# A change to a kernel

A Trainium2 kernel in raw Bass. Each change is traced through the code before it is run; then its result is given, and at the end why.

## The inputs

From the reference program:

~~~python
D_MODEL = 2048
BATCH = 1
SEQ = 256
DEPTH = 1
CHUNK = 64
QUERY_BLOCK = 128
SB_HEADS = 8
SB_HEAD_DIM = 128
MLA_HEADS = 8
MLA_NOPE_DIM = 128
MLA_ROPE_DIM = 64
MLA_V_DIM = 128
MLA_Q_RANK = 768
MLA_KV_RANK = 512
N_BRANCHES = 2
D_FF = -(-8 * D_MODEL // (3 * 256)) * 256
ROPE_THETA = 10000.0
NORM_EPS = 1e-6
NEG_INF = -1e30
SB_WIDTH = SB_HEADS * SB_HEAD_DIM
MLA_QK_DIM = MLA_NOPE_DIM + MLA_ROPE_DIM
IN_WIDTHS = [SB_WIDTH, SB_WIDTH, SB_WIDTH, MLA_Q_RANK, MLA_KV_RANK, MLA_ROPE_DIM, N_BRANCHES * D_MODEL]
D_IN = int(sum(IN_WIDTHS))
IN_OFFSETS = [int(o) for o in np.cumsum(IN_WIDTHS)[:-1]]
DEPTH_2 = 2
GRID_W = 64
N_MIXERS = 2
BLOCK_Q = 128
CHUNK_2 = 128
RMS_EPS = 1e-6
LN_EPS = 1e-5
A_HEADS = 16
A_KV_HEADS = 4
A_HEAD_DIM = D_MODEL // A_HEADS
A_GROUP = A_HEADS // A_KV_HEADS
A_WIDTH = A_HEADS * A_HEAD_DIM
A_KV_WIDTH = A_KV_HEADS * A_HEAD_DIM
A_IN = 2 * A_WIDTH + 2 * A_KV_WIDTH
R_HEADS = 8
R_QK_DIM = D_MODEL // R_HEADS
R_V_DIM = 2 * R_QK_DIM
def setup_inputs(seed=0):
    out = dict(first_inputs(seed))
    for name, value in second_inputs(seed + 1).items():
        if name != "x":
            out[name + "_2"] = value
    return out
def setup_inputs(seed=0):
    import zlib
    import numpy as np
    out = dict(_drawn_inputs(seed))
    spreads = {}
    factors = {'q_norm': 2.935, 'attn_q_gain_2': 8.0, 'attn_k_gain_2': 8.0}
    for name, (base, spread) in spreads.items():
        noise = np.random.default_rng([zlib.crc32(name.encode()), seed]).standard_normal(out[name].shape)
        drawn = base * np.exp(spread * noise) if base else spread * noise
        out[name] = __import__('jax').numpy.asarray(drawn.astype(out[name].dtype))
    for name, factor in factors.items():
        out[name] = (out[name] * factor).astype(out[name].dtype)
    return out
~~~

## The kernel

This version passes the check below. Parts that the changes do not touch are left out, as marked.

~~~python
from contextlib import ExitStack
import numpy as np
import concourse.bass as bass
from concourse import mybir
F32, F32R, I32 = mybir.dt.float32, mybir.dt.float32r, mybir.dt.int32
ALU = mybir.AluOpType
ACT = mybir.ActivationFunctionType
AX = mybir.AxisListType
ds = bass.ds
P = 128
T = 2
TOK = T * P
D = 2048
DK = D // P
SB_H, HD = 8, 128
MLA_H, ROPE, QK_DIM = 8, 64, 192
# ... lines 17 to 26 left out
R = 4
UE = 1024
CW = 512
UNITS = {}
# ... lines 31 to 34 left out
    UNITS[_name] = _n
    _n += _u
N_UNITS = _n
# ... lines 38 to 40 left out
def at_least(eng, sem, value):
    if not (isinstance(value, int) and value <= 0):
        eng.wait_ge(sem, value)
def repeat(eng, n, body, own=None, last=False):
    if own:
        own.enter()
    body(0)
    if own:
        own.measured()
    end = n - 1 if last else n
    if end > 1:
        with eng.Fori(1, end) as i:
            if own:
                own.at(i)
            body(i)
    if last:
        if own:
            own.at(n - 1)
        body(n - 1)
    if own:
        own.leave(n)
class Own:
    def __init__(self, eng, sem):
        self.eng, self.sem = eng, sem
        self.base, self.k, self.i, self.per = 0, 0, 0, 0
    def mark(self, instruction):
        instruction.then_inc(self.sem, 1)
        self.k += 1
# ... lines 69 to 86 left out
def slot_of(base, i, per):
    return base % R, base // R + i * (per // R), base + i * per
def build(nc, x, xT, positions, g_pre, w_in, b_gate, g_lat, w_uq, w_ukv, w_o_sb, w_o_mla, w_out, g_post_mix,
# ... lines 90 to 93 left out
    with ExitStack() as ctx:
# ... lines 95 to 97 left out
        def place(name, shape, dt, offset):
            n = 4
            for s in shape[1:]:
                n *= s
            assert offset + n <= lo_end + size, (name, offset + n - lo_end, size)
            return nc.alloc_sbuf_tensor_at(name, shape, dt, offset=offset)
        def put(name, shape, dt):
            t = place(name, shape, dt, top[0])
            n = 4
            for s in shape[1:]:
                n *= s
            top[0] += -(-n // 32) * 32
            return t
        raw = put("raw", [P, R, UE], F32)
        whi = put("whi", [P, R, UE], F32R)
        wlo = put("wlo", [P, R, UE], F32R)
# ... lines 114 to 117 left out
        ident = put("ident", [P, P], F32)
# ... lines 119 to 124 left out
        gffn_c = put("gffn_c", [P, DK], F32)
        glat_c = put("glat_c", [P, 10], F32)
        cos_m = put("cos_m", [P, T, ROPE], F32)
        sin_m = put("sin_m", [P, T, ROPE], F32)
        r1 = put("r1", [P, 2], F32)
        rlat = put("rlat", [P, 4], F32)
        r2 = put("r2", [P, 2], F32)
        ssum = put("ssum", [P, 16], F32)
# ... lines 133 to 139 stand in the diff
        rs_h = put("rs_h", [P, 16], F32)
        nmax = put("nmax", [P, 4, 2], F32)
        psum_ = put("psum_", [P, 4, 2], F32)
        prec = put("prec", [P, 4, 2], F32)
        stats = put("stats", [P, 2, 4, 6], F32)
        mv = put("mv", [P, 2, 2], F32)
        lg = put("lg", [P, 16], F32)
        h0 = -(-top[0] // 512) * 512
        h = place("h", [P, T, D], F32, h0)
        K = 1024
# ... lines 150 to 164 left out
        W = h0 + 86 * K
# ... lines 166 to 188 left out
        osh1 = place("osh1", [P, 4, TOK], F32R, h0 + 40 * K)
        osl1 = place("osl1", [P, 4, TOK], F32R, h0 + 44 * K)
        gbc1 = place("gbc1", [P, D], F32, W)
        tmp1 = place("tmp1", [P, D], F32, W + 8 * K)
        actT = place("actT", [P, 44, TOK], F32, h0 + 16 * K)
        osh2 = place("osh2", [P, 4, TOK], F32R, h0 + 60 * K)
        osl2 = place("osl2", [P, 4, TOK], F32R, h0 + 64 * K)
        gbc2 = place("gbc2", [P, D], F32, h0 + 68 * K)
        tmp2 = place("tmp2", [P, D], F32, h0 + 76 * K)
# ... lines 198 to 200 left out
        osh3 = place("osh3", [P, 4, TOK], F32R, h0 + 56 * K)
        osl3 = place("osl3", [P, 4, TOK], F32R, h0 + 60 * K)
# ... lines 203 to 225 left out
        rgT = place("rgT", [P, 32, TOK], F32, h0 + 76 * K)
        rt = place("rt", [P, CW], F32, h0 + 108 * K)
# ... lines 228 to 233 stand in the diff
        whole = [acc[:].rearrange("p a b c -> p (a b c)"), aux[:].rearrange("p a c -> p (a c)")]
        names = {}
        def sem(name):
            if name not in names:
                names[name] = ctx.enter_context(nc.semaphore(name))
            return names[name]
        landed = [sem(f"weights_landed{s}") for s in range(R)]
        hi_done, lo_done, used = sem("hi_done"), sem("lo_done"), sem("unit_used")
        consts, act_own, dve_own = sem("consts"), sem("act_own"), sem("dve_own")
        block = ctx.enter_context(nc.Block())
        @block.sync
        def _(sp):
            def load(base, i, per, src, width):
                slot, turn, n = slot_of(base, i, per)
# ... lines 248 to 252 left out
                sp.dma_start(dst, src).then_inc(landed[slot], 16)
# ... lines 254 to 257 left out
            def rows(name, n_kt, w):
                def body(i):
                    for k in range(2):
                        for half in range(2):
                            load(UNITS[name] + 2 * k + half, i, 4,
                                 w[ds(i * 2 * P + k * P, P), half * UE:(half + 1) * UE], UE)
                repeat(sp, n_kt // 2, body)
# ... lines 265 to 281 left out
            def up(i):
# ... lines 283 to 288 left out
            rows("aout", DK, a_w_out)
            def ret(i):
                cols = [i * CW, i * CW + 2048, i * 1024 + 4096, i * 1024 + 4608, i * 1024 + 8192, i * 1024 + 8704]
                for c, col in enumerate(cols):
                    chunk(UNITS["ret"] + 8 * c, i, 48, r_w_in, 8, col)
            repeat(sp, 4, ret)
# ... lines 295 to 301 stand in the diff
        def _(pool):
            def bring(name, pairs):
# ... lines 304 to 306 left out
            bring("consts", [(ident[:], c_ident), (gffn_c[:], g_ffn), (glat_c[:], g_lat),
                             (pos_i[:], positions), (invf[:], c_invf.partition_broadcast(P))])
            bring("masks", [(mask_raw[:, 0:P], c_ntri), (mask_raw[:, P:2 * P], c_nones),
                            (mask_raw[:, 2 * P:5 * P], c_mask_sb), (mask_raw[:, 5 * P:9 * P], c_mask_mla)])
# ... lines 311 to 331 stand in the diff
                              (dist[:, 0], c_dist_f.rearrange("(t p) n -> p t n", p=P)),
                              (dist[:, 1], c_dist_b.rearrange("(t p) n -> p t n", p=P)),
# ... lines 334 to 346 stand in the diff
                pe.matmul(dst, lh, rh, start=start, stop=False, skip_group_check=True)
                pe.matmul(dst, lh, rl, start=False, stop=False, skip_group_check=True)
                return pe.matmul(dst, ll, rh, start=False, stop=stop, skip_group_check=True)
            def unit(base, i, per, pair, kt0, restart=None, sh=xh, sl=xl, width=CW):
                slot, turn, n = slot_of(base, i, per)
                pe.wait_ge(lo_done, n + 1)
                for k in range(2):
                    for t in range(T):
                        tok = slice(t * P, (t + 1) * P)
# ... lines 356 to 358 left out
                last.then_inc(used, 1)
            def turn_blocks(src, blocks, bank0=0):
                for b in range(blocks):
                    for t in range(T):
# ... lines 363 to 392 stand in the diff
                        pe.wait_ge(sem(name + "_stage"), i * 4 + k + 3)
                        for half in range(2):
                            slot, turn, n = slot_of(UNITS[name] + 4 + 2 * k + half, i, 8)
                            pe.wait_ge(lo_done, n + 1)
                            for c in range(2):
                                for t in range(T):
                                    tok = slice(t * P, (t + 1) * P)
                                    cols = slice(c * CW, (c + 1) * CW)
                                    buf = (k + 2) % 4
# ... lines 402 to 410 stand in the diff
                at_least(pe, sem(name + "_cpA"), c)
                at_least(pe, sem(name + "_cpD"), c)
# ... lines 413 to 493 left out
            for c in range(4):
# ... lines 495 to 500 left out
                for u in range(2):
                    slot, turn, n = slot_of(UNITS["ukv"] + 2 * c + u, 0, 4)
                    pe.wait_ge(lo_done, n + 1)
                    for k in range(2):
                        for t in range(T):
                            tok = slice(t * P, (t + 1) * P)
# ... lines 507 to 563 left out
            def mla_logits(n, hh):
# ... lines 565 to 568 left out
                for t in range(T):
                    tok, keys = slice(t * P, (t + 1) * P), slice(0, (t + 1) * P)
                    cols = slice(t * TOK, t * TOK + (t + 1) * P)
# ... lines 572 to 614 left out
            def mix(i):
                for u in range(8):
                    if u % 4 == 0:
# ... lines 618 to 620 left out
                        at_least(pe, sem(f"mix_free{u // 4}"), i)
                    unit(UNITS["mix"] + u, i, 8, u // 4, 2 * u, MLA_H, yTh, yTl)
                    if u == 3 and not (isinstance(i, int) and i == 0):
                        mix_turn(i - 1)
            repeat(pe, 4, mix)
            def mix_turned():
# ... lines 627 to 655 stand in the diff
            def up_turn(j):
                pe.wait_ge(sem("up_dve"), j + 1)
                at_least(pe, sem("up_cpA"), j)
# ... lines 659 to 661 left out
            def up(i):
                first = isinstance(i, int) and i == 0
                at_least(pe, sem("up_act"), i)
                for u in range(4 if first else 0, 16):
                    if first and u in (4, 6):
                        pe.wait_ge(sem("ffn_xlo"), u // 2 + 5)
                    if u == 8:
                        at_least(pe, sem("up_dve"), i)
                    unit(UNITS["up"] + u, i, 16, u // 8, 2 * (u % 8))
                    if u == 3 and not (isinstance(i, int) and i == 0):
                        up_turn(i - 1)
            repeat(pe, 11, up)
            def up_turned():
# ... lines 675 to 681 stand in the diff
                at_least(pe, sem("a_cpA"), c)
                at_least(pe, sem("a_cpD"), c)
# ... lines 684 to 703 left out
            def ag_logits(n, e, kv):
                pe.wait_ge(sem("ag_q"), n + 1)
                at_least(pe, sem("ag_exp"), n - 1)
                for t in range(T):
                    tok = slice(t * P, (t + 1) * P)
# ... lines 709 to 719 left out
            def ag_values(n, kv):
                pe.wait_ge(sem("ag_pl"), n + 1)
                at_least(pe, sem("ag_o"), n)
                for t in range(T):
                    tok = slice(t * P, (t + 1) * P)
# ... lines 725 to 762 left out
            def ag_free(half):
# ... lines 764 to 769 left out
            def ag_turned():
                pe.wait_ge(sem("ag_exp"), 16)
# ... lines 772 to 778 stand in the diff
                at_least(pe, sem("r_qlo"), 2 * n)
                turn_blocks(s1, 4).then_inc(sem("r_ctr"), 1)
# ... lines 781 to 789 left out
            def r_out(i, hh):
                pe.wait_ge(sem("r_pl"), i * 2 + hh + 1)
                pe.wait_ge(sem("r_evD"), i * 6 + hh + 3)
                for t in range(T):
                    tok = slice(t * P, (t + 1) * P)
# ... lines 795 to 801 left out
            def ret(i):
# ... lines 803 to 829 left out
            def r_free(half):
                pe.wait_ge(sem("r_evA"), 23 + half)
                pe.wait_ge(sem("r_evD"), 23 + half)
# ... lines 833 to 840 left out
        def _(act):
            own = Own(act, act_own)
            A = nc.scalar.activation
            def split(base, i, per):
                slot, turn, n = slot_of(base + R, i, per)
# ... lines 846 to 853 stand in the diff
                    act.wait_ge(used, i * 8 + UNITS[name] + 2 * kt0 - 6)
                else:
                    act.wait_ge(used, UNITS[name] - 8)
                A(sh[:, kt0 % 4], src[:, kt] if isinstance(kt, int) else src[:, ds(kt, 1)].squeeze(1),
                      ACT.Copy).then_inc(sem(name + "_sthi"), 1)
            def rows(name, n_kt, src, sh, turned):
                base = UNITS[name]
                turned()
                for u in range(4):
                    split(base + u, 0, 4)
                for kt in (4, 5):
                    stage(name, src, sh, kt)
                def body(i, more=True):
                    for k in range(4):
                        for half in range(2):
                            split(base + 4 + 2 * k + half, i, 8)
                        if more or k < 2:
                            stage(name, src, sh, 6 + k, i)
                repeat(act, (n_kt - 4) // 4 - 1, body)
                body((n_kt - 4) // 4 - 1, more=False)
# ... lines 874 to 883 left out
            def x_hi(k):
                if k in pieces:
                    act.wait_ge(sem(f"x_in{pieces.index(k)}"), 16)
                A(xh[:, k], xT_raw[:, k], ACT.Copy, scale=gpre_c[:, k:k + 1]).then_inc(sem("x_hi"), 1)
# ... lines 888 to 903 left out
                act.wait_ge(sem(name + "_tr"), c + 1)
# ... lines 905 to 944 left out
            def lat_hi(blocks):
                for b in blocks:
                    act.wait_ge(sem("lat_tr"), b // 2 + 1)
                    A(latTh[:, b], aux[:, b // 2 % 4, (b % 2) * TOK:(b % 2 + 1) * TOK], ACT.Copy,
                      scale=glat_c[:, b:b + 1]).then_inc(sem("lat_hi"), 1)
# ... lines 950 to 1047 left out
            def mla_stage(n, hh, i):
                at_least(act, sem("mla_v"), n - 1)
                A(mqh[:, hh, 0], at(qnT, n), ACT.Copy)
                half = slice(hh * ROPE, (hh + 1) * ROPE)
# ... lines 1052 to 1109 left out
            def mix_turned():
# ... lines 1111 to 1114 left out
            def bank_ready(name, end, b):
                if b < 7:
                    act.wait_ge(sem("bank_done"), BANKED[name] + b + 1)
                else:
                    act.wait_ge(used, end)
            def squares(name, end, b):
                bank_ready(name, end, b)
                if b >= 4:
                    act.wait_ge(sem("ss_banks"), BANKED[name] // 7 * 8 + b - 3)
                A((s0, s1)[b % 4 // 2][:, b % 2], banks[b], ACT.Square,
                  accum_out=ssum[:, b:b + 1]).then_inc(sem("ss_banks"), 1)
            def hi_of_tile(name, t, b, gain=None):
                act.wait_ge(sem(name + "_tr"), 4 * t + b + 1)
                src, dst = banks[4 * t + b], xh[:, 4 * b:4 * b + 4, t * P:(t + 1) * P]
                if gain is None:
                    last = A(dst, src.rearrange("p (k n) -> p k n", k=4), ACT.Copy)
                else:
# ... lines 1132 to 1152 stand in the diff
                    act.wait_ge(sem("ss_ffn") if t else sem("ss_banks"), 2 if t else 8)
                    for half in range(2):
                        A((s0, s1)[half][:].rearrange("p a b -> p (a b)"), h[:, t, half * 1024:(half + 1) * 1024], ACT.Square,
                          accum_out=ssum[:, 8 + 2 * t + half:9 + 2 * t + half]).then_inc(sem("ss_ffn"), 1)
# ... lines 1157 to 1159 left out
            def up(i):
                for u in range(16):
# ... lines 1162 to 1169 left out
                    if u == 7:
                        if isinstance(i, int) and i == 0:
                            act.wait_ge(sem("dve_stage"), DVE_STAGE["r2"])
                        act.wait_ge(used, i * 16 + UNITS["up"] + 8)
                        for t in range(T):
                            last = A(s0[:, t], acc[:, 0, t], ACT.Silu, scale=r2[:, t:t + 1])
                        last.then_inc(sem("up_act"), 1)
            repeat(act, 11, up, last=True)
            def up_turned():
                up_cp(10)
# ... lines 1180 to 1186 stand in the diff
                A(s0[:, 0], acc[:, pair, 0], ACT.Copy).then_inc(sem("a_evA"), 1)
            def a_sq(c):
# ... lines 1189 to 1203 left out
            for c in range(4, 6):
# ... lines 1205 to 1210 left out
                else:
                    act.wait_ge(used, UNITS["aqkv"] + 48)
# ... lines 1213 to 1216 left out
            def ag_exp(n, e):
                act.wait_ge(sem("ag_max"), n + 1)
                at_least(act, sem("ag_ptr"), n - 1)
                for t in range(T):
                    last = A(ap_[:, e % 2, t], aux[:, e % 2, t * TOK:(t + 1) * TOK], ACT.Exp,
                             bias=nmax[:, e, t:t + 1], accum_out=psum_[:, e, t:t + 1])
# ... lines 1223 to 1230 left out
            def ag_silu(g, pair):
                act.wait_ge(used, g * 8 + UNITS["ag"] + 8)
# ... lines 1233 to 1267 left out
            repeat(act, 2, ag, last=True)
            ag_silu(3, 1)
            def ag_turned():
                ag_cp(3, aux[:, 0])
# ... lines 1272 to 1278 stand in the diff
                A(lg[:], lg[:], ACT.Ln, scale=-1.0, bias=1.0).then_inc(sem("act_stage"), 1)
            def r_ev(i, c):
                act.wait_ge(used, i * 48 + 8 * (c + 1) + UNITS["ret"])
                if c == 0:
                    A(s0[:, 0], acc[:, 0, 0], ACT.Copy).then_inc(sem("r_evA"), 1)
                elif c == 1:
                    at_least(act, sem("r_rot"), i * 2 + 1)
                    A(s0[:, 0], acc[:, 1, 0], ACT.Copy, scale=R_QK ** -0.5).then_inc(sem("r_evA"), 1)
# ... lines 1287 to 1307 left out
            def ret(i):
# ... lines 1309 to 1332 left out
            repeat(act, 4, ret, last=True)
            def r_turned():
                r_gcp(7)
# ... lines 1336 to 1345 stand in the diff
            V = nc.vector
            def f32(x_):
                return x_.bitcast(F32)
# ... lines 1349 to 1352 left out
            def split(base, i, per):
                slot, turn, n = slot_of(base + R, i, per)
# ... lines 1355 to 1362 stand in the diff
                if kt0 >= 4:
                    dve.wait_ge(used, i * 8 + UNITS[name] + 2 * kt0 - 6)
                else:
                    dve.wait_ge(used, UNITS[name] - 8)
                V.tensor_tensor(sl[:, kt0 % 4], at(src, kt), f32(sh[:, kt0 % 4]), ALU.subtract).then_inc(sem(name + "_stage"), 1)
            def rows(name, n_kt, src, sh, sl, turned):
                base = UNITS[name]
                turned()
                for u in range(4):
                    split(base + u, 0, 4)
                for kt in (4, 5):
                    stage(name, src, sh, sl, kt)
                def body(i, more=True):
                    for k in range(4):
                        for half in range(2):
                            split(base + 4 + 2 * k + half, i, 8)
                        if more or k < 2:
                            stage(name, src, sh, sl, 6 + k, i)
                repeat(dve, (n_kt - 4) // 4 - 1, body)
                body((n_kt - 4) // 4 - 1, more=False)
# ... lines 1383 to 1390 left out
            def rsqrt_one(c, meanwhile):
                v, y, t_, ti, vh = (x_[:, c:c + 1] for x_ in (rs_v, rs_y, rs_t, rs_i, rs_h))
                own.mark(V.tensor_scalar(ti, v.bitcast(I32), 1, None, ALU.logical_shift_right))
                own.step(V.tensor_scalar(vh, v, -0.5, None, ALU.mult))
                seeded = V.tensor_scalar(y.bitcast(I32), ti, -1.0, RSQRT_SEED, ALU.mult, ALU.add)
                for n in range(3):
                    own.mark(seeded if n == 0 else V.scalar_tensor_tensor(y, t_, 1.5, y, ALU.add, ALU.mult))
                    ready = own.now()
                    meanwhile(n)
                    dve.wait_ge(dve_own, ready)
                    own.step(V.scalar_tensor_tensor(t_, y, vh, y, ALU.mult, ALU.mult))
                own.mark(V.scalar_tensor_tensor(y, t_, 1.5, y, ALU.add, ALU.mult))
                meanwhile(3)
                own.wait()
# ... lines 1405 to 1423 left out
                dve.wait_ge(sem(name + "_tr"), c + 1)
# ... lines 1425 to 1593 left out
            def mla_stage(n, hh, i):
                dve.wait_ge(sem("mla_sthi"), n + 1)
                V.tensor_tensor(mql[:, hh, 0], at(qnT, n), f32(mqh[:, hh, 0]), ALU.subtract)
                half = slice(hh * ROPE, (hh + 1) * ROPE)
# ... lines 1598 to 1641 left out
            def mix(i):
# ... lines 1643 to 1656 left out
                dve.wait_ge(used, i * 8 + UNITS["mix"] + 8)
# ... lines 1658 to 1661 left out
                V.tensor_tensor(s0[:], s0[:], s1[:], ALU.add).then_inc(sem("mix_dve"), 1)
            repeat(dve, 4, mix, last=True)
            def mix_turned():
# ... lines 1665 to 1668 left out
            def bank_ready(name, end, b):
                if b < 7:
                    dve.wait_ge(sem("bank_done"), BANKED[name] + b + 1)
                else:
                    dve.wait_ge(used, end)
            def lo_of_tile(name, t, b, gain=None):
                dve.wait_ge(sem(name + "_xhi"), 4 * t + b + 1)
                src, tok = banks[4 * t + b], slice(t * P, (t + 1) * P)
                if gain is None:
                    last = V.tensor_tensor(xl[:, 4 * b:4 * b + 4, tok], src.rearrange("p (k n) -> p k n", k=4),
                                           f32(xh[:, 4 * b:4 * b + 4, tok]), ALU.subtract)
                else:
                    for k in range(4):
                        kt = 4 * b + k
# ... lines 1683 to 1701 stand in the diff
                    for b in range(4):
# ... lines 1703 to 1712 stand in the diff
                own.step(V.tensor_scalar(rs_v[:, 0:2], ssum[:, 0:2], 1.0 / D, EPS, ALU.mult, ALU.add))
                rsqrt(2)
                own.step(V.tensor_copy(r2[:], rs_y[:, 0:2]))
                V.tensor_copy(mark[:], rs_y[:, 0:1]).then_inc(sem("dve_stage"), 1)
# ... lines 1717 to 1719 left out
            def up(i):
# ... lines 1721 to 1729 left out
                dve.wait_ge(used, i * 16 + UNITS["up"] + 16)
                dve.wait_ge(sem("up_act"), i + 1)
                for t in range(T):
                    last = V.scalar_tensor_tensor(s0[:, t], acc[:, 1, t], r2[:, t:t + 1], s0[:, t], ALU.mult, ALU.mult)
                last.then_inc(sem("up_dve"), 1)
            repeat(dve, 11, up, last=True)
            def up_turned():
                up_cp(10)
                dve.wait_ge(sem("up_cpA"), 11)
# ... lines 1739 to 1745 stand in the diff
                own.mark(V.tensor_tensor(cgs[:, 2 * w], ctab[:, 0], gain.broadcast_to([P, T, HD]), ALU.mult))
                for q in range(4):
                    other = q ^ 1
                    own.mark(V.tensor_tensor(cgs[:, 2 * w + 1, :, 32 * q:32 * q + 32], ctab[:, 1, :, 32 * q:32 * q + 32],
                                             gain[:, :, 32 * other:32 * other + 32].broadcast_to([P, T, 32]), ALU.mult))
            own.wait()
            def a_ev(c, pair, done):
                dve.wait_ge(used, done)
# ... lines 1754 to 1836 left out
            def ag(i):
                for c in range(2):
# ... lines 1839 to 1844 left out
                    V.tensor_tensor(kvl[:, c, 1].rearrange("p (t d) -> p t d", t=T), av[:, :, ds(g * HD, HD)],
                                    f32(kvh[:, c, 1]).rearrange("p (t d) -> p t d", t=T),
                                    ALU.subtract).then_inc(sem("ag_kv"), 1)
# ... lines 1848 to 1868 left out
            def ag_turned():
# ... lines 1870 to 1872 left out
                V.tensor_copy(mark[:], rs_y[:, 0:1]).then_inc(sem("dve_stage"), 1)
# ... lines 1874 to 1876 left out
            def add_layer_norm(product, end, tab, done, name=None):
                def cols(x_, b):
                    return x_[:, b * CW:(b + 1) * CW]
                def added(t, b):
                    bank_ready(product, end, 4 * t + b)
                    own.mark(V.scalar_tensor_tensor(cols(h[:, t], b), cols(h[:, t], b), float(ALPHA), banks[4 * t + b],
                                                    ALU.mult, ALU.add))
# ... lines 1884 to 1904 stand in the diff
                        V.scalar_tensor_tensor(cols(h[:, t], b), cols(h[:, t], b), rs_y[:, t:t + 1], cols(tab[:, 1], b),
                                               ALU.mult, ALU.add).then_inc(sem(done), 1)
                if name:
                    for b in range(4):
                        lo_of_tile(name, 1, b)
            dve.wait_ge(sem("gains_in"), 64)
            add_layer_norm("aout", UNITS["ret"], lng1, "attn_done", "r")
            def r_ev(i, c):
                dve.wait_ge(used, i * 48 + 8 * (c + 1) + UNITS["ret"])
# ... lines 1914 to 1918 left out
                elif c < 4:
                    dve.wait_ge(sem("r_evA"), i * 6 + c + 1)
                    V.tensor_tensor(rvl[:, c - 2], acc[:, c % 2], f32(rvh[:, c - 2]), ALU.subtract).then_inc(sem("r_evD"), 1)
# ... lines 1922 to 1932 left out
            def r_decay_arg(n, hh):
                head = n
                own.step(V.tensor_scalar(dmat[:, hh], dist[:, 0], at2(lg, head), None, ALU.mult))
                V.scalar_tensor_tensor(dmat[:, hh], dist[:, 1], at2(lg, head + 8), dmat[:, hh], ALU.mult,
                                       ALU.add).then_inc(sem("r_dexp"), 1)
            def at2(t_, n):
                return t_[:, n:n + 1] if isinstance(n, int) else t_[:, ds(n, 1)]
            def r_qlo(n, which):
                for b in range(2):
                    dve.wait_ge(sem("r_qhi"), n * 2 + b + 1)
                    V.tensor_tensor(flat(rql[:, which, 2 * b:2 * b + 2]), aux[:, b],
                                    f32(flat(rqh[:, which, 2 * b:2 * b + 2])), ALU.subtract).then_inc(sem("r_qlo"), 1)
# ... lines 1945 to 1969 left out
            def ret(i):
# ... lines 1971 to 2016 left out
            dve.wait_ge(sem("gains_in"), 96)
# ... lines 2018 to 2026 left out
        rows, keys = t * P + np.arange(P)[:, None], np.arange(TOK)[None, :]
        mask_mla[:, t] = np.where(keys // 64 <= rows // 64, 0, BIG)
    half = ROPE // 2
# ... lines 2030 to 2074 left out
~~~

## The check

Each version is built for the chip and then run in the instruction-level simulator with its race detector on. The run must end, and the outputs must be finite and agree with the reference within bounds. A version can fail by a data race, a semaphore race, a deadlock, NaN or inf, wrong values, a read of memory that it has not written, or a refusal by the build. The simulator fills memory that was never written with NaN and refuses most reads of bytes that still belong to an earlier tile.

## Change 1, to the kernel above

~~~diff
--- before.py
+++ after.py
@@ -133,7 +133,6 @@
         rs_v = put("rs_v", [P, 16], F32)
         rs_y = put("rs_y", [P, 16], F32)
         rs_t = put("rs_t", [P, 16], F32)
-        shift = put("shift", [P, 1], F32)
         warm = put("warm", [P, 2], F32)
         mark = put("mark", [P, 1], F32)
         rs_i = put("rs_i", [P, 16], I32)
@@ -228,6 +227,28 @@
         osh4 = place("osh4", [P, 4, TOK], F32R, h0 + 16 * K)
         osl4 = place("osl4", [P, 4, TOK], F32R, h0 + 20 * K)
         lng2 = place("lng2", [P, 2, D], F32, h0 + 32 * K)
+        apart = {}
+        def set_apart(first, places):
+            for j, at_kb in enumerate(places):
+                apart[first + j] = place(f"apart{first + j}", [P, 2, UE], F32R, h0 + at_kb * K)
+        set_apart(UNITS["up"] - 2 * R, (48, 56, 64, 72))
+        set_apart(UNITS["aqkv"] - 2 * R, (84, 92, 100, 16))
+        set_apart(UNITS["ret"] - 2 * R, (16, 24, 32, 80))
+        set_apart(N_UNITS - 2 * R, (24, 48, 56, 64))
+        set_apart(UNITS["up"], (102, 16, 24, 32))
+        set_apart(UNITS["aqkv"], (24, 32, 40, 48))
+        set_apart(UNITS["ret"], (88, 96, 40, 48))
+        def halves(slot, n):
+            if isinstance(n, int) and n in apart:
+                return apart[n][:, 0], apart[n][:, 1]
+            return whi[:, slot], wlo[:, slot]
+        def used_first(n):
+            if isinstance(n, int):
+                if n in apart:
+                    return 0
+                if n - R in apart:
+                    return n - 2 * R + 1
+            return n - R + 1
         acc = ctx.enter_context(nc.psum_tensor("acc", [P, 2, T, CW], F32))
         aux = ctx.enter_context(nc.psum_tensor("aux", [P, 4, CW], F32))
         banks = [acc[:, 0, 0], acc[:, 0, 1], acc[:, 1, 0], acc[:, 1, 1], aux[:, 0], aux[:, 1], aux[:, 2], aux[:, 3]]
@@ -295,7 +316,7 @@
             rows("rout", 32, r_w_out)
             for n in range(4 * T):
                 t, cols = n // 4, slice(n % 4 * CW, (n % 4 + 1) * CW)
-                sp.wait_ge(sem("result" if t else "result0"), n % 4 + 1)
+                sp.wait_ge(sem("result"), n + 1)
                 sp.dma_start(out[t * P:(t + 1) * P, cols], h[:, t, cols]).then_inc(sem("stored"), 16)
             sp.wait_ge(sem("stored"), 16 * 4 * T)
         @block.gpsimd
@@ -311,21 +332,14 @@
             pool.wait_ge(sem("dve_stage"), DVE_STAGE["mla_end"])
             pool.dma_start(h[:], x.rearrange("(t p) n -> p t n", p=P)).then_inc(sem("x_again"), 16)
             bring("gains_in", [(gbc1[:], g_post_mix.partition_broadcast(P))])
-            def lo_between(phase):
-                for u in range(4):
-                    slot, turn, n = slot_of(UNITS[phase] + u, 0, R)
-                    pool.wait_ge(hi_done, n + 1)
-                    nc.gpsimd.tensor_tensor(wlo[:, slot], raw[:, slot], whi[:, slot].bitcast(F32),
-                                            ALU.subtract).then_inc(lo_done, 1)
-            lo_between("up")
+            pool.wait_ge(used, UNITS["up"])
             bring("gains_in", [(gbc2[:], g_post_ffn.partition_broadcast(P))])
-            lo_between("aqkv")
+            pool.wait_ge(used, UNITS["aqkv"])
             bring("tables_in", [(gtab[:, 0], a_q_gain.partition_broadcast(P)), (gtab[:, 1], a_k_gain.partition_broadcast(P)),
                               (ctab[:, 0], c_cos_a.rearrange("(t p) n -> p t n", p=P)),
                               (ctab[:, 1], c_sin_a.rearrange("(t p) n -> p t n", p=P))])
             pool.wait_ge(sem("dve_stage"), DVE_STAGE["attn_end"])
             bring("gains_in", [(lng1[:, 0], ln_gain[0].partition_broadcast(P)), (lng1[:, 1], ln_bias[0].partition_broadcast(P))])
-            lo_between("ret")
             pool.wait_ge(sem("attn_done"), 5)
             bring("tables_in", [(rcs[:, 0], c_cos_r.rearrange("(t p) n -> p t n", p=P)),
                               (rcs[:, 1], c_sin_r.rearrange("(t p) n -> p t n", p=P)),
@@ -334,13 +348,6 @@
                               (lg[:], r_decay.partition_broadcast(P))])
             pool.wait_ge(sem("dve_stage"), DVE_STAGE["ret_end"])
             bring("gains_in", [(lng2[:, 0], ln_gain[1].partition_broadcast(P)), (lng2[:, 1], ln_bias[1].partition_broadcast(P))])
-            pool.wait_ge(sem("gains_in"), 96)
-            for b in range(4):
-                cols = slice(b * CW, (b + 1) * CW)
-                pool.wait_ge(sem("scaled"), b + 1)
-                nc.gpsimd.tensor_tensor(h[:, 0, cols], h[:, 0, cols], lng2[:, 0, cols], ALU.mult).then_inc(sem("gained"), 1)
-                pool.wait_ge(sem("gained"), b + 1)
-                nc.gpsimd.tensor_tensor(h[:, 0, cols], h[:, 0, cols], lng2[:, 1, cols], ALU.add).then_inc(sem("result0"), 1)
         @block.tensor
         def _(pe):
             def three(dst, lh, ll, rh, rl, start, stop):
@@ -363,30 +370,36 @@
                         last = pe.transpose(aux[:, bank0 + b // 2, (b % 2) * TOK + t * P:(b % 2) * TOK + (t + 1) * P],
                                             src[:, t, b * P:(b + 1) * P], ident[:])
                 return last
-            def rows(name, n_kt, sh, sl, free, turned):
-                def by_tile(i):
+            def turn_block(t, b, done, name):
+                pe.wait_ge(sem(done), 4 * t + b + 1)
+                for j in range(4):
+                    last = pe.transpose(banks[4 * t + b][:, j * P:(j + 1) * P],
+                                        h[:, t, (4 * b + j) * P:(4 * b + j + 1) * P], ident[:])
+                last.then_inc(sem(name + "_tr"), 1)
+            def turn_after(bank, blocks, done, name):
+                for b in blocks.get(bank, ()):
+                    turn_block(0, b, done, name)
+            def rows(name, n_kt, sh, sl, free, turned, meanwhile=None):
+                def by_tile():
                     for t in range(T):
                         tok = slice(t * P, (t + 1) * P)
                         for half in range(2):
-                            if i == 0 and t == 0:
+                            if t == 0:
                                 free(half)
                             for c in range(2):
                                 cols = slice(c * CW, (c + 1) * CW)
                                 for k in range(2):
-                                    slot, turn, n = slot_of(UNITS[name] + 4 * i + 2 * k + half, 0, 4)
+                                    slot, turn, n = slot_of(UNITS[name] + 2 * k + half, 0, 4)
                                     if t == 0 and c == 0:
-                                        pe.wait_ge(sem(name + "_stage"), i * 2 + k + 1)
+                                        pe.wait_ge(sem(name + "_stage"), k + 1)
                                         pe.wait_ge(lo_done, n + 1)
-                                    buf = (2 * i + k) % 4
-                                    last = three(banks[4 * t + 2 * half + c], sh[:, buf, tok], sl[:, buf, tok],
-                                                 whi[:, slot, cols], wlo[:, slot, cols], start=i == 0 and k == 0, stop=False)
+                                    last = three(banks[4 * t + 2 * half + c], sh[:, k, tok], sl[:, k, tok],
+                                                 whi[:, slot, cols], wlo[:, slot, cols], start=k == 0, stop=False)
                                     if t == 1 and c == 1 and k == 0:
                                         last.then_inc(used, half + 1)
                                 if (t, half, c) == (1, 1, 1):
                                     last.then_inc(used, 1)
-                                elif i:
-                                    last.then_inc(sem("bank_done"), 1)
-                        if i == 0 and t == 0:
+                        if t == 0:
                             turned()
                 def body(i):
                     for k in range(4):
@@ -402,9 +415,44 @@
                                     last = three(banks[4 * t + 2 * half + c], sh[:, buf, tok], sl[:, buf, tok],
                                                  whi[:, slot, cols], wlo[:, slot, cols], start=False, stop=False)
                             last.then_inc(used, 1)
-                by_tile(0)
-                repeat(pe, (n_kt - 4) // 4, body)
-                by_tile(n_kt // 2 - 1)
+                def half_body():
+                    for k in range(2):
+                        kt = n_kt - 6 + k
+                        pe.wait_ge(sem(name + "_stage"), kt + 1)
+                        for half in range(2):
+                            slot, turn, n = slot_of(UNITS[name] + 2 * kt + half, 0, 4)
+                            pe.wait_ge(lo_done, n + 1)
+                            for c in range(2):
+                                for t in range(T):
+                                    tok = slice(t * P, (t + 1) * P)
+                                    cols = slice(c * CW, (c + 1) * CW)
+                                    last = three(banks[4 * t + 2 * half + c], sh[:, kt % 4, tok], sl[:, kt % 4, tok],
+                                                 whi[:, slot, cols], wlo[:, slot, cols], start=False, stop=False)
+                            last.then_inc(used, 1)
+                def deep():
+                    for t in range(T):
+                        tok = slice(t * P, (t + 1) * P)
+                        for half in range(2):
+                            for c in range(2):
+                                cols = slice(c * CW, (c + 1) * CW)
+                                for kt in range(n_kt - 4, n_kt):
+                                    slot, turn, n = slot_of(UNITS[name] + 2 * kt + half, 0, 4)
+                                    hi, lo = halves(slot, n)
+                                    if t == 0 and c == 0:
+                                        pe.wait_ge(sem(name + "_stage"), kt + 1)
+                                        pe.wait_ge(lo_done, n + 1)
+                                    last = three(banks[4 * t + 2 * half + c], sh[:, kt % 4, tok], sl[:, kt % 4, tok],
+                                                 hi[:, cols], lo[:, cols], start=False, stop=False)
+                                if (t, half, c) == (1, 1, 1):
+                                    last.then_inc(used, 2 * R)
+                                else:
+                                    last.then_inc(sem("bank_done"), 1)
+                                if t == 1 and meanwhile:
+                                    meanwhile(2 * half + c)
+                by_tile()
+                repeat(pe, (n_kt - 8) // 4, body)
+                half_body()
+                deep()
             def turned(name, c):
                 pe.wait_ge(sem(name + "_evA"), c + 1)
                 pe.wait_ge(sem(name + "_evD"), c + 1)
@@ -627,29 +675,24 @@
                 mix_turn(3)
                 pe.wait_ge(sem("mix_cpA"), 4)
                 pe.wait_ge(sem("mix_cpD"), 4)
-            rows("out", DK, osh1, osl1, lambda half: pe.wait_ge(sem(f"mix_free{half}"), 4), mix_turned)
-            def turn_tile(t, done, name):
-                for b in range(4):
-                    pe.wait_ge(sem(done), 4 * t + b + 1)
-                    for j in range(4):
-                        last = pe.transpose(banks[4 * t + b][:, j * P:(j + 1) * P],
-                                            h[:, t, (4 * b + j) * P:(4 * b + j + 1) * P], ident[:])
-                    last.then_inc(sem(name + "_tr"), 1)
+            rows("out", DK, osh1, osl1, lambda half: pe.wait_ge(sem(f"mix_free{half}"), 4), mix_turned,
+                 lambda bank: turn_after(bank, {1: (0, 1), 2: (2, 3)}, "mixer_done", "ffn"))
             def first_units(name, phase, done):
-                turn_tile(0, done, name)
                 for t in range(T):
                     if t == 1:
-                        turn_tile(1, done, name)
+                        for b in range(4):
+                            turn_block(1, b, done, name)
                     tok = slice(t * P, (t + 1) * P)
                     for u in range(4):
                         slot, turn, n = slot_of(UNITS[phase] + u, 0, 4)
+                        hi, lo = halves(slot, n)
                         if t == 0:
                             pe.wait_ge(lo_done, n + 1)
                         if u % 2 == 0:
                             pe.wait_ge(sem(name + "_xlo"), 4 * t + u // 2 + 1)
                         for k in range(2):
                             last = three(acc[:, 0, t], xh[:, 2 * u + k, tok], xl[:, 2 * u + k, tok],
-                                         whi[:, slot, k * CW:(k + 1) * CW], wlo[:, slot, k * CW:(k + 1) * CW],
+                                         hi[:, k * CW:(k + 1) * CW], lo[:, k * CW:(k + 1) * CW],
                                          start=u == 0 and k == 0, stop=False)
                         if t == 1:
                             last.then_inc(used, 1)
@@ -675,7 +718,8 @@
                 up_turn(10)
                 pe.wait_ge(sem("up_cpA"), 11)
                 pe.wait_ge(sem("up_cpD"), 11)
-            rows("down", 44, osh2, osl2, lambda half: pe.wait_ge(sem("up_dve" if half else "up_act"), 11), up_turned)
+            rows("down", 44, osh2, osl2, lambda half: pe.wait_ge(sem("up_dve" if half else "up_act"), 11), up_turned,
+                 lambda bank: turn_after(bank, {1: (0, 1), 2: (2, 3)}, "ffn_done", "a"))
             first_units("a", "aqkv", "ffn_done")
             def a_turn(c):
                 pe.wait_ge(sem("a_rot"), c + 1)
@@ -772,7 +816,8 @@
                 ag_turn(3, aux)
                 pe.wait_ge(sem("ag_cpA"), 4)
                 pe.wait_ge(sem("ag_cpD"), 4)
-            rows("aout", DK, osh3, osl3, ag_free, ag_turned)
+            rows("aout", DK, osh3, osl3, ag_free, ag_turned,
+                 lambda bank: turn_after(bank, {2: (0, 1, 2, 3)}, "attn_done", "r"))
             first_units("r", "ret", "attn_done")
             def r_turn(n):
                 pe.wait_ge(sem("r_rot"), n + 1)
@@ -846,8 +891,8 @@
                 if isinstance(n, int) and n >= N_UNITS:
                     return
                 act.wait_ge(landed[slot], 16 * (turn + 1))
-                at_least(act, used, n - R + 1)
-                A(whi[:, slot], raw[:, slot], ACT.Copy).then_inc(hi_done, 1)
+                at_least(act, used, used_first(n))
+                A(halves(slot, n)[0], raw[:, slot], ACT.Copy).then_inc(hi_done, 1)
             def stage(name, src, sh, kt0, i=0):
                 kt = i * 4 + kt0
                 if kt0 >= 4:
@@ -1132,21 +1177,24 @@
                     for k in range(4):
                         last = A(dst[:, k], src[:, k * P:(k + 1) * P], ACT.Copy, scale=gain[:, 4 * b + k:4 * b + k + 1])
                 last.then_inc(sem(name + "_xhi"), 1)
-            def between(product, name, phase, gain=None, normed=True):
-                for b in range(8 if normed else 0):
-                    squares(product, UNITS[phase], b)
-                    if b == 5:
-                        split(UNITS[phase] - R, 0, R)
-                if not normed:
-                    split(UNITS[phase] - R, 0, R)
-                split(UNITS[phase] - R + 1, 0, R)
+            def between(product, n_kt, name, phase, gain=None, normed=True):
+                act.wait_ge(sem(product + "_stage"), n_kt)
                 for b in range(4):
+                    split(UNITS[phase] - R + b, 0, R)
+                    if normed:
+                        squares(product, UNITS[phase], b)
+                for b in range(4):
+                    if normed and b == 0:
+                        squares(product, UNITS[phase], 4)
+                        squares(product, UNITS[phase], 5)
+                    if normed and b == 2:
+                        squares(product, UNITS[phase], 6)
                     hi_of_tile(name, 0, b, gain)
-                    if b < 2:
-                        split(UNITS[phase] - R + b + 2, 0, R)
+                if normed:
+                    squares(product, UNITS[phase], 7)
                 for b in range(4):
                     hi_of_tile(name, 1, b, gain)
-            between("out", "ffn", "up", gffn_c)
+            between("out", DK, "ffn", "up", gffn_c)
             def h_squares():
                 for t in range(T):
                     act.wait_ge(sem("mixer_done"), 4 * t + 4)
@@ -1180,7 +1228,7 @@
                 act.wait_ge(sem("up_cpA"), 11)
                 act.wait_ge(sem("up_cpD"), 11)
             rows("down", 44, actT, osh2, up_turned)
-            between("down", "a", "aqkv")
+            between("down", 44, "a", "aqkv")
             def a_ev(c, pair, done):
                 act.wait_ge(used, done)
                 at_least(act, sem("a_rot"), c)
@@ -1272,7 +1320,7 @@
                 act.wait_ge(sem("ag_cpA"), 4)
                 act.wait_ge(sem("ag_cpD"), 4)
             rows("aout", DK, agT, osh3, ag_turned)
-            between("aout", "r", "ret", normed=False)
+            between("aout", DK, "r", "ret", normed=False)
             def log_decays():
                 act.wait_ge(sem("tables_in"), 144)
                 own.step(A(lg[:], lg[:], ACT.Exp, scale=-float(np.log(2.0))))
@@ -1336,10 +1384,6 @@
                 act.wait_ge(sem("r_gcpA"), 8)
                 act.wait_ge(sem("r_gcpD"), 8)
             rows("rout", 32, rgT, osh4, r_turned)
-            act.wait_ge(sem("shift_in"), 1)
-            for b in range(4):
-                cols = slice(b * CW, (b + 1) * CW)
-                A(h[:, 0, cols], h[:, 0, cols], ACT.Identity, scale=rs_y[:, 0:1], bias=shift[:, 0:1]).then_inc(sem("scaled"), 1)
         @block.vector
         def _(dve):
             own = Own(dve, dve_own)
@@ -1355,8 +1399,9 @@
                 if isinstance(n, int) and n >= N_UNITS:
                     return
                 dve.wait_ge(hi_done, n + 1)
-                at_least(dve, used, n - R + 1)
-                V.tensor_tensor(wlo[:, slot], raw[:, slot], f32(whi[:, slot]), ALU.subtract).then_inc(lo_done, 1)
+                at_least(dve, used, used_first(n))
+                hi, lo = halves(slot, n)
+                V.tensor_tensor(lo, raw[:, slot], f32(hi), ALU.subtract).then_inc(lo_done, 1)
             def stage(name, src, sh, sl, kt0, i=0):
                 kt = i * 4 + kt0
                 dve.wait_ge(sem(name + "_sthi"), kt + 1)
@@ -1683,19 +1728,16 @@
                         last = V.scalar_tensor_tensor(xl[:, kt, tok], src[:, k * P:(k + 1) * P], gain[:, kt:kt + 1],
                                                       f32(xh[:, kt, tok]), ALU.mult, ALU.subtract)
                 last.then_inc(sem(name + "_xlo"), 1)
-            def add_normed(n_before, name, gain_row, tmp, done, gain=None):
+            def add_normed(product, n_before, name, phase, gain_row, tmp, done, gain=None):
                 def cols(x_, b):
                     return x_[:, b * CW:(b + 1) * CW]
-                for t in range(T):
-                    for b in range(4):
-                        dve.wait_ge(sem("ss_banks"), n_before + 4 * t + b + 1)
-                        if t == 1:
-                            dve.wait_ge(sem(done), b + 1)
-                        own.mark(V.tensor_tensor(cols(tmp, b), banks[4 * t + b], cols(gain_row, b), ALU.mult))
-                        if t == 1 and b:
-                            lo_of_tile(name, 0, b - 1, gain)
+                def gained(t, b):
+                    bank_ready(product, UNITS[phase], 4 * t + b)
                     if t == 1:
-                        lo_of_tile(name, 0, 3, gain)
+                        dve.wait_ge(sem(done), b + 1)
+                    own.mark(V.tensor_tensor(cols(tmp, b), banks[4 * t + b], cols(gain_row, b), ALU.mult))
+                def added(t):
+                    dve.wait_ge(sem("ss_banks"), n_before + 4 * t + 4)
                     own.step(V.tensor_reduce(rs_t[:, 8 + t:9 + t], ssum[:, 4 * t:4 * t + 4], AX.X, ALU.add))
                     own.step(V.tensor_scalar(rs_v[:, t:t + 1], rs_t[:, 8 + t:9 + t], 1.0 / D, EPS, ALU.mult, ALU.add))
                     rsqrt_one(t, lambda b: None)
@@ -1703,10 +1745,20 @@
                         V.scalar_tensor_tensor(cols(h[:, t], b), cols(tmp, b), rs_y[:, t:t + 1], cols(h[:, t], b),
                                                ALU.mult, ALU.add).then_inc(sem(done), 1)
                 for b in range(4):
+                    split(UNITS[phase] - R + b, 0, R)
+                    gained(0, b)
+                added(0)
+                for b in range(3):
+                    gained(1, b)
+                    lo_of_tile(name, 0, b, gain)
+                lo_of_tile(name, 0, 3, gain)
+                gained(1, 3)
+                added(1)
+                for b in range(4):
                     lo_of_tile(name, 1, b, gain)
             dve.wait_ge(sem("x_again"), 16)
             dve.wait_ge(sem("gains_in"), 16)
-            add_normed(0, "ffn", gbc1, tmp1, "mixer_done", gffn_c)
+            add_normed("out", 0, "ffn", "up", gbc1, tmp1, "mixer_done", gffn_c)
             def ffn_norm():
                 dve.wait_ge(sem("ss_ffn"), 4)
                 own.step(V.tensor_tensor(ssum[:, 0:2], ssum[:, 8:12:2], ssum[:, 9:13:2], ALU.add))
@@ -1739,7 +1791,7 @@
                 dve.wait_ge(sem("up_cpD"), 11)
             rows("down", 44, actT, osh2, osl2, up_turned)
             dve.wait_ge(sem("gains_in"), 32)
-            add_normed(8, "a", gbc2, tmp2, "ffn_done")
+            add_normed("down", 8, "a", "aqkv", gbc2, tmp2, "ffn_done")
             dve.wait_ge(sem("tables_in"), 64)
             for w in range(2):
                 gain = gtab[:, w:w + 1]
@@ -1884,21 +1936,18 @@
                     return own.now()
                 for t in range(T):
                     for b in range(4):
+                        if t == 0 and name:
+                            split(end - R + b, 0, R)
+                        if t == 1 and b == 3 and name:
+                            lo_of_tile(name, 0, 3)
                         ready = added(t, b)
-                        if t == 1 and b and name:
-                            lo_of_tile(name, 0, b - 1)
                         dve.wait_ge(dve_own, ready)
                         own.mark(V.bn_stats(stats[:, t, b], cols(h[:, t], b)))
-                    if t == 1 and name:
-                        lo_of_tile(name, 0, 3)
+                        if t == 1 and b < 3 and name:
+                            lo_of_tile(name, 0, b)
                     own.wait()
                     own.step(V.bn_aggr(mv[:, t], stats[:, t].rearrange("p a b -> p (a b)")))
                     own.step(V.tensor_scalar(rs_v[:, t:t + 1], mv[:, t, 1:2], LN_EPS, None, ALU.add))
-                    if t == 0 and not name:
-                        rsqrt_one(0, lambda b: None)
-                        V.scalar_tensor_tensor(shift[:], mv[:, 0, 0:1], -1.0, rs_y[:, 0:1], ALU.mult,
-                                               ALU.mult).then_inc(sem("shift_in"), 1)
-                        continue
                     rsqrt_one(t, lambda b: own.mark(V.scalar_tensor_tensor(
                         cols(h[:, t], b), cols(h[:, t], b), mv[:, t, 0:1], cols(tab[:, 0], b), ALU.subtract, ALU.mult)))
                     for b in range(4):
~~~

### Trace

1. The diff in order.
 - `shift` is dropped.
 - Seven `set_apart` groups place 8 KiB tiles over the region from `h0`. `halves` and `used_first` are new.
 - The store loop waits on one `result` semaphore up to 8.
 - Pool loses `lo_between` three times and gains `wait_ge(used, UNITS["up"])` and `wait_ge(used, UNITS["aqkv"])`. It also loses the final gain and bias work on `h[:, 0]`.
 - PE: `rows` becomes `by_tile`, a shorter `repeat`, `half_body` and `deep` over four k tiles. Tile 0's transposes run inside `deep` through `meanwhile`. `first_units` reads `halves`.
 - Scalar and vector: splits use `halves` and `used_first`, and `between`, `add_normed` and `add_layer_norm` are reordered.

2. Unit counting in `rows`, n_kt = 16: 32 units. `by_tile` covers kt 0,1 (4 units). `repeat` runs (16-8)//4 = 2 bodies over kt 2..9 (16 units). `half_body` covers kt 10,11 (4 units) and `deep` covers kt 12..15 (8 units), giving 32. For n_kt = 44: 4 + 9·8 + 4 + 8 = 88. For n_kt = 32: 4 + 48 + 4 + 8 = 64. In `by_tile`, `used` gains half+1 at (c=1, k=0), so 1 then 2, plus 1 at the end: 4. `half_body` adds 4 and `deep` adds 2R = 8. Totals are right.

3. Which units are apart? With R = 4, the first groups are the last eight units' first four, `UNITS["up"]-8..-5`, the second groups are `UNITS["up"]..+3`. Units -4..-1 stay in `whi` and `wlo`. `used_first` gives 0 for an apart unit. For n-4 apart it gives n-7: for n = up-4 that is up-11, wanting unit up-12 or later? Ring slot of up-4 was last held in `whi` by unit n-8 = up-12, used when `used >= up-11`. This matches. For n = up+4, the ring slot was last held by up-4, and `used_first` is up-3, met only at `used = up`. Also right.

4. `raw` slots: does the load of unit n wait for the split of n-4? The load's waits are left out, but the loader presumably waits for `lo_done`; lines 248 to 252 are not visible. The old scheme split into `whi` with raw freed by splits, and apart units still increment `hi_done` and `lo_done`, so that count is unchanged.

5. Are the apart n values ints at the split? `rows` calls the last body with `more=False` and i = (n_kt-4)//4 - 1 as an int. For n_kt = 16, i = 2. Its splits cover units base+24..31, the last eight. All eight are int. The first four are apart (up-8..up-5) and the next four follow. `slot_of(base + R, i, per)` with base+4+..: n = UNITS+R+4+j+16 = UNITS+24+j, correct. The repeat's bodies i=0,1 cover UNITS+8..23, none apart. For n_kt = 44 the last body is i = 9: UNITS+8+72 = +80..87. Correct. For 32, i = 6: 56..63. Correct.

6. The units at phase +0..3 are split by `split(UNITS[phase] - R + b, 0, R)`, giving n = phase+b, int and apart. Next, units phase+4..: for `up` the splits are in `up(i)` with `repeat(act, 11, up, last=True)`; body(0) is int, so u = 0 gives n = up+4 and `used_first` = up-3. Unit up+8, slot of up+4: `used_first` = up+5. Right. After `rout` there is no phase, and n >= N_UNITS returns.

7. Does PE ever look up an apart unit as a ring slot? `deep` uses `halves`; `first_units` uses `halves`; `half_body` covers UNITS+20..23 for 16, not apart. `up` starts at u = 4 on the first trip. Right.

8. `stage` waits for kt 12..15. `stage` kt0 = 6..9 waits `used >= i*8 + UNITS + 2*kt0 - 6`. For kt = 15: i = 2, kt0 = 7: 16+UNITS+8 = UNITS+24. That is the value after `half_body`, so kt 11 is consumed. Its buffer 15 % 4 = 3 was held by kt 11. For kt = 14 the value is UNITS+22, after kt 10. For kt = 12 and 13 (i = 1, kt0 = 8, 9) it is UNITS+18 and +20, after kt 8 and 9. All are reachable before `deep`.

9. Splits reachable before `deep`? Unit up-4 wants `used >= up-11`; at the end of `half_body` `used` = up-8. Unit up-1 wants up-8. Reachable. On ACT's order, body(2) does splits 24, 25, stage 14, splits 26, 27, stage 15, 28..31. No cycle: stage 15 needs UNITS+24, which needs lo_done through unit 23 only.

10. Overlap of the apart tiles with live data during `out` (h0+48,56,64,72; live 48..80 KiB). `h` holds 0..16, `osh1/osl1` 40..48, `gbc1` at `W` = 86..94, `tmp1` 94..102. `yTh` and other mix data lie in left-out lines. The `up` units sit at 102..110 and 16..40. For the `down` rows, `actT` spans 16..60 KiB (44 KiB), `osh2/osl2` 60..68, `gbc2` 68..76, `tmp2` 76..84. Apart pre-`aqkv` at 84, 92, 100 and 16: the fourth, unit aqkv-5, covers 16..24 KiB, which is `actT` k tiles 0..7.

11. Are `actT` tiles 0..7 finished by then? `used_first` = 0 gives no wait, but ACT's split of aqkv-5 lies in the last body, after stages of kt 40 to 42. DVE's `stage` reads `at(src, kt)` of tiles 0..7 long before; ACT must be ordered after DVE. ACT's stage 42 waits `used >= UNITS+78`, which PE reaches after the `_stage` counts of DVE. Ordered. The `aqkv` units at 24..56 cover `actT` tiles 8..39. `act.wait_ge(sem(product + "_stage"), n_kt)` precedes ACT's writes. Tiles are all read. DVE writes `lo` halves after `hi_done`. Closed.

12. `gbc2` at 68..84 is fetched by Pool after `used >= UNITS["up"]`. The pre-`up` apart tiles at 64..80 (64..72 and 72..80) are read by `deep`, whose last matmul raises `used` to up. So the fetch follows. The `up` phase's other readers of 68..76 are none shown. `actT` 16..60 is written in `up`, whereas the `up` first units lie at 16..40 and 102..110. DVE or ACT writes `actT` only after `up_turn(0)`, which follows `first_units` on PE. Closed.

13. `tables_in` after `used >= UNITS["aqkv"]`: formerly it waited for `lo_between("aqkv")`, whose `hi_done` waits came after the ring was free. `gtab` and `ctab` offsets are left out. The `aqkv` first units at 24..56 are read after that point; whether the tables lie there is not printed. `tmp2` and the 84..108 tiles are finished for the latter.

14. The `aout` rows: apart at 16, 24, 32, 80; `osh3/osl3` at 56..64; `ret` units at 88, 96, 40, 48. `lng1` is fetched after `attn_end` with no `used` wait; its place is left out. `rcs`, `dist` and others are fetched after `attn_done >= 5`. In `add_layer_norm`, `attn_done` 5 needs tile 1's statistics, which need `bank_ready` 7, that is `used >= UNITS["ret"]`, so `deep` is finished; `first_units` may still read 88..104 and 40..56. The offsets of these tables are not printed.

15. The `rout` rows: apart 24, 48, 56, 64; `osh4/osl4` 16..24; `lng2` at 32..48; `rgT` 76..108; `rt` 108..110. 24..32, then 48..72: clear of all the other tiles named here. `lng2` is untouched. Apart 24..32 does not meet `lng2`.

16. PSUM: `deep` finishes tile 0 banks 0..3, then tile 1. `turn_after(1, (0, 1))` runs after bank 5's matmuls; it waits `mixer_done >= 1, 2`. `mixer_done` needs `added(0)`: `ss_banks >= 4` from squares 0..3 and DVE's `gained(0, b)`. These need `bank_done` 1..4, all before. ACT's squares 0..3 are interleaved with splits of up..up+3, which need `landed`. The loader needs raw slots free, by `lo_done` of up-4..up-1, done before `deep` passes bank 0. No cycle. Writing bank 0 waits on `mixer_done`, which follows `gained` and `ss_banks`. Closed.

17. `bank_done` counts: `deep` gives 7 per product; BANKED values are multiples of 7. `squares` with b >= 4 waits `ss_banks >= base + b - 3`, ACT's own, for the s0/s1 reuse. `hi_of_tile(0, b)`: b = 0, 1 before square 6. PE's `_tr` 1, 2 come after bank 5; square 4 and 5 need banks 4, 5 done. `hi_of_tile` 2 follows square 6, and `turn_after` at bank 6 supplies it. Square 7 waits `used >= up`. DVE's `gained(1,0)`, `lo_of_tile(0)`, `gained(1,1)`, `lo 1`, `gained(1,2)`, `lo 2`, `lo 3`, `gained(1,3)`: xhi 3, 4 come from ACT, available. No cycle.

18. `xh` overwrites: ACT's `hi_of_tile(0, b)` now runs while `deep` is still multiplying. `deep` reads `osh`, not `xh`. But where do `xh` and `xl` live? They are allocated in left-out lines; in the old kernel they were written after `used`. The old `turn_tile(0)` came after the whole product, so the `xh` writes were later than `deep`. If `xh/xl` are persistent, nothing changes.

19. `aout` with `normed=False`: ACT writes ret units at 88, 96, 40, 48 after `aout_stage >= 16`. `agT` is fully read. `turn_after(2, ...)` waits `attn_done` 1..4 before bank 7. DVE: t=0 four splits and adds, then rsqrt and done 1..4; t=1 b=0 `added` bank 4 available, `lo 0` needs xhi 1, which needs PE after bank 6. ok. `added(1,1)` bank 5, `added(1,2)` bank 6, `lo 2`, then `lo 3`, then `added(1,3)` on `used`. No cycle. `lng1` must be in by then; `gains_in >= 64` depends on Pool's `attn_end`.

20. That gives a Pool question: `tables_in` before it waits only `used >= aqkv`. No wait on `deep` of `aout`. Closed.

21. The `ret_end` fetch and `result`: the store waits `n + 1` on `result`, with DVE raising it 8 times in order. `end` in `split(end - R + b, 0, R)` is UNITS["ret"], int. `rs_y[:, t:t+1]` is DVE-only. The first trip of the final norm with `name=None` uses `rsqrt_one(t, ...)` for both t. Legal.

22. Operands: apart tiles are F32R, `halves` returns [P, UE] slices, `f32(hi)` bitcasts for DVE. Capacity: the largest end is h0+110 KiB, equal to `rt`'s 108 KiB + 2 KiB. No growth.

23. Weighing: counts, ring reuse and cycles close. The riskiest new access is the write of unit aqkv-5 over `actT`, closed by the `used` wait in `stage`. What remains open is table placement in left-out lines. The forecast is a pass.

Verdict before the run: it passes the check (chance of passing: 70 in 100).

### Result

The version failed with a data race.

~~~text
PsumBankConflict: PSUM bank conflict (core 0): Activation READ(acc) and the earlier DVE READ(acc) both use PSUM bank 0, partitions 0-31, and nothing orders them: the earlier instruction is DVE instruction #538 and engine Activation is only synchronized with DVE instructions through #535.
Prior Instruction I-14789 : DVE TensorTensor wait:S[bank_done]>=1 out=[dt.float32@tmp1_126_set:[[2048, 128], [1, 512]]] in=[dt.float32@acc_set:[[2048, 128], [1, 512]], dt.float32@gbc1_125_set:[[2048, 128], [1, 512]]] op=AluOpType.mult  update:S[dve_own]++1
Current Instruction I-11458 : ACT Activation wait:S[bank_done]>=1 out=[dt.float32@s0_54_set:[[1024, 128], [1, 512]], dt.float32@ssum_70_set:[[16, 128], [1, 1]]] in=[dt.float32@acc_set:[[2048, 128], [1, 512]], 0, 1, 0] func=ActivationFunctionType.Square  update:S[ss_banks]++1
~~~

## Trying a fix

PSUM bank 0 has two unordered readers. DVE instruction #538, I-14789, is the multiply of `gained(0, 0)` into `tmp1`; Activation's I-11458 is `squares` for b = 0. Both wait only `bank_done` >= 1, and Activation is synchronized with DVE only through #535. The Trainium skill's PSUM page counts two reads in one bank and quadrant as a collision. The old `add_normed` waited `ss_banks` >= n_before + 4t + b + 1; the change replaced that with `bank_ready`, and the remaining `ss_banks` wait in `added` follows the reads. A repair must put each DVE read behind its own square. Waiting inside `gained` covers both tiles and both calls, "out" and "down", including bank 7, where both engines wait `used`. `add_layer_norm` needs nothing: with `normed=False`, no `squares` run.

~~~diff
--- before.py
+++ after.py
@@ -1733,5 +1733,5 @@
                     return x_[:, b * CW:(b + 1) * CW]
                 def gained(t, b):
-                    bank_ready(product, UNITS[phase], 4 * t + b)
+                    dve.wait_ge(sem("ss_banks"), n_before + 4 * t + b + 1)
                     if t == 1:
                         dve.wait_ge(sem(done), b + 1)
~~~

Each square follows its product bank and raises `ss_banks` by one, so the new counts run 1 to 8, then 9 to 16. Squares 0 to 3 precede `added(0)`; squares 4 and 5 precede the first `hi_of_tile`; square 6 needs `bank_done` 7, and square 7 follows `hi_of_tile` 3, which needs no `gained(1, 3)`. No cycle appears. Memory is unchanged. The main remaining risk is a table in left-out lines overlapping an apart tile, hidden by this first failure. Chance of passing: 77 in 100.

The patched version passed the check.

The pass confirms that ordering each DVE read behind ACT's Square of the same bank removes the race and brings no deadlock; the patched version was not run on a chip. It cures the fault. The rule asks only that the two reads be ordered, so the try's "must" is too strong: a repair that orders each square behind DVE's read, with ACT's order arranged to suit, would meet it too. Where the tables of the left-out lines lie is still not printed; the pass shows only that the check found no fault there. The patch gives up only letting DVE's multiply of a bank start before ACT's Square of it is done. The `ss_banks` wait in `added` is now redundant, and the `product` argument of `add_normed` unused.

## Why change 1 failed

The deciding rule stands in the message and in the Trainium skill's PSUM page: ACT and DVE must not access one bank and 32-partition quadrant at once. A common release by PE orders each reader after the writer, not the two readers with each other. Before the change, ACT's own count stood between them.

On a chip, if the reads overlap in time, that page reports `PSUM_COLLISION`, status 1004 and mostly wrong data in colliding readers.

The trace in hindsight. Step 16 went wrong. It named both readers, "squares 0..3" and DVE's `gained(0, b)`, said they need `bank_done` 1..4, and closed after checking only for a cycle and PE's later write to bank 0. Reader against reader was not examined. Step 17 likewise tested the second-tile banks for cycles only. The removed line `dve.wait_ge(sem("ss_banks"), n_before + 4 * t + b + 1)` beside the added `bank_ready` showed the lost order, and no step listed the waits that went with the old loop.

Step 3 holds: for n = up+4 the ring slot's last holder is up-4 and `used_first` is up-3, met only at `used = up` because `deep` raises `used` by a single 2R increment. Step 14 holds in that `attn_done` 5 needs `used >= UNITS["ret"]` through bank 7. Step 16 also has a slip that did not decide the result: up to the end of bank 0, `deep` waits for `lo_done` only through unit up-2, and unit up-1 is first awaited at bank 2. Step 12 gives `gbc2` as 68..84; it is 68..76, and `tmp2` is 76..84. Step 4 rests on "presumably" for the loader's wait, and step 13 left the table places open. Step 13 also counts `tmp2` as finished at `used >= UNITS["aqkv"]`, but in change 1 `gained(1, 3)` waits for that count before it writes `tmp2`, and `added(1)` reads it after that.

To carry over. When a change lets a second engine read a PSUM bank on the producer's semaphore instead of after the first reader, check reader against reader in the same bank and quadrant, not only readers against the writer.
